# A change to a kernel

A Trainium2 kernel in raw Bass. Each change is traced through the code before it is run; then its result is given, and at the end why.

## The inputs

From the reference program:

~~~python
D_MODEL = 1024
BATCH = 1
SEQ = 256
DEPTH = 1
GLA_HEADS = 4
GLA_DK = 64
GLA_DV = 128
GLA_RANK = 16
GLA_TAU = 16.0
GLA_CHUNK = 64
MOBA_HEADS = 8
MOBA_HD = 64
MOBA_BLOCK = 256
MOBA_TOPK = 3
MOBA_QCHUNK = 64
ROPE_THETA = 10000.0
MIX_WIDTH = GLA_HEADS * GLA_DV + MOBA_HEADS * MOBA_HD
IN_SPLITS = (GLA_HEADS * GLA_DK, GLA_HEADS * GLA_DK, GLA_HEADS * GLA_DV, GLA_HEADS * GLA_DV,
             GLA_RANK, MOBA_HEADS * MOBA_HD, MOBA_HEADS * MOBA_HD, MOBA_HEADS * MOBA_HD)
IN_WIDTH = sum(IN_SPLITS)
PEER_HEADS = 8
PEER_NKEYS = 128
PEER_N = PEER_NKEYS * PEER_NKEYS
PEER_QDIM = 256
PEER_TOPK = 16
PEER_TOKCHUNK = 128
EPS = 1e-6
DEPTH_2 = 2
PLE_DIM = 256
BLOCK = 128
SB_HEADS = 8
SB_DIM = 64
SB_WIDTH = SB_HEADS * SB_DIM
HG_HEADS = 4
HG_DK = 128
HG_DV = 128
HG_QK = HG_HEADS * HG_DK
HG_V = HG_HEADS * HG_DV
HG_CHUNK = 64
AB_SPLITS = [SB_WIDTH] * 3 + [HG_QK] * 2 + [HG_V] * 2
AB_IN = sum(AB_SPLITS)
AB_OUT = SB_WIDTH + HG_V
SW_HEADS = 16
SW_KV_HEADS = 4
def setup_inputs(seed=0):
    out = dict(first_inputs(seed))
    for name, value in second_inputs(seed + 1).items():
        if name != "x":
            out[name + "_2"] = value
    return out
def setup_inputs(seed=0):
    import zlib
    import numpy as np
    out = dict(_drawn_inputs(seed))
    spreads = {}
    factors = {'gla_b_alpha': 2.838,
     'gla_out_norm_w': 4.944,
     'moba_q_norm_w': 8.0,
     'moba_k_norm_w': 8.0,
     'mix_scale': 5.554,
     'norm2_w': 25.589,
     'mix_norm_2': 3.925,
     'hg_out_norm_2': 7.07,
     'q_norm_2': 8.0,
     'k_norm_2': 8.0,
     'sinks_2': 64.0,
     'ffn_norm_2': 3.456,
     'ffn_conv_b_2': 3.612,
     'ple_norm_2': 64.0,
     'rel_bias_2': 4.992}
    for name, (base, spread) in spreads.items():
        noise = np.random.default_rng([zlib.crc32(name.encode()), seed]).standard_normal(out[name].shape)
        drawn = base * np.exp(spread * noise) if base else spread * noise
        out[name] = __import__('jax').numpy.asarray(drawn.astype(out[name].dtype))
    for name, factor in factors.items():
        out[name] = (out[name] * factor).astype(out[name].dtype)
    return out
~~~

## The kernel

This version passes the check below. Parts that the changes do not touch are left out, as marked.

~~~python
from contextlib import ExitStack
import numpy as np
import concourse.bass as bass
from concourse import mybir
F32 = mybir.dt.float32
F32R = mybir.dt.float32r
U32 = mybir.dt.uint32
ALU = mybir.AluOpType
ACT = mybir.ActivationFunctionType
AX = mybir.AxisListType.X
P = 128
D = 1024
S = 256
TT = S // P
KC = D // P
EPS = 1e-6
NEG = -1e30
GH, GDK, GDV, GRANK, CH = 4, 64, 128, 16, 64
HD = 64
# ... lines 20 to 23 left out
FT = DFF // P
LEVELS = [1, 2, 4, 8, 16, 32]
BANK = 512
PLAN = [("vecs", 1), ("norm0_0", 2), ("norm0_1", 2), ("win", 2), ("gr", 1), ("conv", 1), ("relb", 1),
        ("win_1", 1), ("alpha", 1), ("win_1b", 1), ("win_2", 2), ("gla_cum", 2), ("gla_dec", 1), ("win_3", 4), ("win_5", 1), ("gla_T", 2), ("mb_T", 4), ("win_5b", 1),
# ... lines 29 to 42 stand in the diff
PLAN += [("cout", 3), ("norm6_0", 2), ("cout_last", 1), ("norm6_1", 2), ("up1", FT),
         ("down1_0", 2), ("norm7_0", 2), ("down1_1", 2), ("pT1", 1), ("gate1_first", 1), ("norm7_1", 2), ("gate1_mid", 1),
         ("proj1_0", 2), ("gate1", 2), ("proj1_1", 2)]
J, N = {}, {}
_at = 0
for _name, _n in PLAN:
    J[_name], N[_name] = _at, _n
    _at += _n
END = {k: J[k] + N[k] for k in J}
# ... lines 52 to 69 left out
def shape_constants():
# ... lines 71 to 73 left out
    cols, at = [], {}
# ... lines 75 to 85 left out
    half = HD // 2
# ... lines 87 to 109 left out
def build(nc, a, out, at):
    ctx = ExitStack()
    with ctx:
        sems = {}
        def sem(name):
            if name not in sems:
                sems[name] = ctx.enter_context(nc.semaphore(name))
            return sems[name]
        def sb(name, shape, dt=F32):
            return ctx.enter_context(nc.sbuf_tensor(name, shape, dt))
        SLOT, HALF = 4096, 2048
        O_RAW, O_HI, O_LO, O_SCR, O_XN, O_X, O_T, O_PROJ, O_A, O_B, O_END = np.cumsum(
# ... lines 122 to 126 left out
        RAW = place("weights_raw", [P, 2 * SLOT], O_RAW)
# ... lines 128 to 131 left out
        XN = place("x_norm", [P, TT, D], O_XN)
        X = place("x_res", [P, TT, D], O_X)
        T = place("work_t", [P, KC * S], O_T)
        XHI = place("x_normT_hi", [P, KC, S], O_T, F32R)
        XN_PLE = place("x_norm_ple", [P, TT, D], O_SCR)
        XLO = place("x_normT_lo", [P, KC, S], O_B + 2048, F32R)
        PROJ = place("proj", [P, 7168], O_PROJ)
# ... lines 139 to 143 left out
        A = place("work_a", [P, 4096], O_A)
# ... lines 145 to 147 left out
        C = sb("consts", [P, sum(n for _, n in at.values())])
        VEC = sb("vec_cols", [P, 72])
        CONV = sb("conv_cols", [P, 2, 4 * 2 * FT])
        GAIN = sb("gain_rows", [P, 2 * GDV + 4 * HD])
        ALB = sb("alpha_bias", [P, GH * GDK])
        SINK = sb("sink_rows", [P, SWH])
        SS = sb("stats", [P, 120])
        PS = ctx.enter_context(nc.psum_tensor("ps", [P, 8, BANK], F32))
        def const(name):
            o, n = at[name]
            return C[:, o:o + n]
        ident, cum, suf, incl, ones = (const(n) for n in ("ident", "cum", "suf", "incl", "ones"))
        causal_add = const("causal_add")
# ... lines 161 to 166 stand in the diff
        QK_GAIN = [GAIN[:, 2 * GDV + n * HD:2 * GDV + (n + 1) * HD] for n in range(4)]
        proj_in = PROJ[:, 0:6144].rearrange("p (t n) -> p t n", t=TT)
        proj_ab = PROJ[:, 0:7168].rearrange("p (t n) -> p t n", t=TT)
        proj_c = PROJ[:, 0:3072].rearrange("p (t n) -> p t n", t=TT)
# ... lines 171 to 175 left out
        PT = A[:, 2048:4096].rearrange("p (b t) -> p b t", t=P)
        def window_weights(u, b, n=1):
            o = b % 8 * P
            cols = proj_c[:, b // 8, o:o + n * P] if u % 2 else A[:, 2048 + o:2048 + o + n * P]
# ... lines 180 to 193 left out
        gG, gE = (A[:, n:n + 512] for n in (2048, 2560))
# ... lines 195 to 257 left out
        GATE = A[:, 2048:4096].rearrange("p (t n) -> p t n", t=TT)
# ... lines 259 to 261 left out
        pe_done, evac_done = sem("pe_done"), sem("evac_done")
# ... lines 263 to 265 left out
        xn_ready = [sem(f"xn_ready{t}") for t in range(TT)]
# ... lines 267 to 277 left out
        RING = 4
# ... lines 279 to 305 left out
        for name, n, h, src in PIECES:
# ... lines 307 to 313 left out
            if name.startswith("down"):
                w.used = (sem("down_used"), (FP - 1) * int(name[-1]) + n + 1) if n < FP - 1 else (pe_done, END[name + "_1"])
# ... lines 316 to 333 left out
        def split_lo(eng, name, n):
            w = pieces[name, n]
            eng.wait_ge(raw_loaded[w.h], w.landed)
            eng.wait_ge(hi_ready[w.h], w.count)
            eng.tensor_tensor(w.lo[:, :], w.raw[:, :], w.hi[:, :].bitcast(F32), ALU.subtract).then_inc(lo_ready[w.h], 1)
# ... lines 339 to 345 left out
        def _(sp):
# ... lines 347 to 351 left out
            def load(name, n):
                w = pieces[name, n]
                free(name, n)
                sp.dma_start(part(w.raw, w.src.shape[1]), w.src).then_inc(raw_loaded[w.h], 16)
            sp.dma_start(C[:, 0:P], a["c_small"][:, 0:P]).then_inc(sem("ident_loaded"), 16)
            for t in range(TT):
                sp.dma_start(X[:, t, :], a["x"][0, t * P:(t + 1) * P, :]).then_inc(sem(f"x_loaded{t}"), 16)
# ... lines 359 to 374 left out
            for dst, src in ((LB_GAIN, a["gla_out_norm_w"]), (HG_GAIN, a["hg_out_norm_2"]), (QK_GAIN[0], a["moba_q_norm_w"]),
                             (QK_GAIN[1], a["moba_k_norm_w"]), (QK_GAIN[2], a["q_norm_2"]), (QK_GAIN[3], a["k_norm_2"]),
                             (ALB[:, :], a["gla_b_alpha"]), (SINK[:, :], a["sinks_2"])):
                sp.dma_start(dst, src[0].partition_broadcast(P)).then_inc(sem("gain_loaded"), 16)
# ... lines 379 to 383 left out
            sp.wait_ge(evac_done, END["relb"])
            sp.dma_start(bias_scratch.rearrange("h (t u) -> h t u", u=PER),
                         BROW[:, 0:PER].unsqueeze(1).broadcast_to([SWH, P, PER])).then_inc(sem("bias_written"), 16)
            sp.wait_ge(pe_done, END["gla_A"])
# ... lines 388 to 391 left out
            sp.wait_ge(evac_done, END["mb_O1"])
# ... lines 393 to 405 left out
            sp.wait_ge(pe_done, END["hg_L5"])
# ... lines 407 to 409 left out
            def ffn_loads(l):
                def load_up(h, col):
                    src = up_w[l].rearrange("(c p) (g n) -> p c g n", p=P, g=2)
                    dst = RAW[:, h * HALF:(h + 1) * HALF].rearrange("p (c g n) -> p c g n", c=KC, g=2)
                    for g in range(2):
                        sp.dma_start(dst[:, :, g, :], src[:, :, g, bass.ds(col, P)]).then_inc(raw_loaded[h], 16)
# ... lines 416 to 443 left out
            sp.wait_ge(pe_done, END["proj0_1"])
# ... lines 445 to 450 left out
            for t in range(TT):
                sp.wait_ge(sem("ple_added"), 2 * TT + 2 * t + 2)
                sp.dma_start(out[0, t * P:(t + 1) * P, :], X[:, t, :]).then_inc(sem("out_written"), 16)
            sp.wait_ge(sem("out_written"), 16 * TT)
        @block.gpsimd
        def _(pool):
            def split(name, n):
                w = pieces[name, n]
                pool.wait_ge(raw_loaded[w.h], w.landed)
                pool.wait_ge(hi_ready[w.h], w.count)
                for c0 in range(0, HALF, BANK):
                    c = slice(c0, c0 + BANK)
                    ins = pool.tensor_tensor(w.lo[:, c], w.raw[:, c], w.hi[:, c].bitcast(F32), ALU.subtract)
                ins.then_inc(lo_ready[w.h], 1)
# ... lines 465 to 477 left out
            pool.wait_ge(pe_done, END["gla_T"])
# ... lines 479 to 562 left out
        def _(act):
# ... lines 564 to 569 left out
            def root(dst, src, n):
                root_no[0] += 1
                act.wait_ge(sem("sumsq_ready"), root_no[0])
                nc.scalar.activation(dst, src, ACT.Sqrt, bias=eps_col, scale=1.0 / n).then_inc(rstd, 1)
            def x_hi(j, col=None, pairs=PAIRS, jobs=(0, 1, 2, 3)):
                for n in jobs:
                    m = pairs[n]
                    act.wait_ge(pe_done, j + n + 1)
                    if col is None:
                        ins = act.copy(XHI[:, 2 * m:2 * m + 2, :], PS[:, (j + n) % 8, :].rearrange("p (c t) -> p c t", c=2))
                    for c in range(0 if col is None else 2):
                        f = 2 * m + c
                        ins = nc.scalar.activation(XHI[:, f, :], PS[:, (j + n) % 8, c * S:(c + 1) * S], ACT.Copy,
                                                   scale=VEC[:, col + f:col + f + 1])
# ... lines 584 to 590 stand in the diff
                norm_no[t] += 1
                act.wait_ge(*first)
                nc.scalar.activation(xn[:, t, 0:BANK], X[:, t, 0:BANK], ACT.Square,
                                     accum_out=SS[:, 96 + 2 * t:97 + 2 * t]).then_inc(sem("squares"), 1)
                act.wait_ge(*second)
                nc.scalar.activation(xn[:, t, BANK:D], X[:, t, BANK:D], ACT.Square,
                                     accum_out=SS[:, 97 + 2 * t:98 + 2 * t]).then_inc(sem("squares"), 1)
                act.wait_ge(sem("squares"), 2 * root_of - 1)
                nc.scalar.activation(SS[:, 100 + t:101 + t], SS[:, 96 + 2 * t:97 + 2 * t], ACT.Identity, bias=eps_col,
                                     scale=1.0 / D).then_inc(sem("half_mean"), 1)
                act.wait_ge(sem("squares"), 2 * root_of)
# ... lines 602 to 608 stand in the diff
                    cols = slice(m * BANK, (m + 1) * BANK)
                    nc.scalar.activation(xn[:, t, cols], X[:, t, cols], ACT.Copy, scale=SS[:, 2 + t:3 + t]).then_inc(xn_ready[t], 1)
            def added(job):
                return (evac_done, job + 1)
            def norm_hi(k, t):
                for half in range(2):
                    j = J[f"norm{k}_{t}"] + half
                    act.wait_ge(pe_done, j + 1)
                    for c in range(4):
                        f = 4 * half + c
                        col = NORM_COL[k] + f
                        ins = nc.scalar.activation(XHI[:, f, t * P:(t + 1) * P], PS[:, j % 8, c * P:(c + 1) * P], ACT.Copy,
                                                   scale=VEC[:, col:col + 1])
                    ins.then_inc(sem("norm_hi_ready"), 1)
            def split(name, n):
                split_hi(act, act.copy, name, n)
            eps_col = SS[:, 95:96]
            rows = [("norm1_w", 8), ("mix_norm_2", 16), ("ffn_norm_2", 16), ("ple_norm_2", 16), ("mix_scale", 8), ("norm2_w", 8)]
            r = 0
            for name, n in rows:
                act.dma_start(VROW[r:r + n, :], a[name].rearrange("l (c p) -> (l c) p", p=P)).then_inc(sem("vec_loaded"), 16)
                r += n
# ... lines 631 to 640 stand in the diff
                split("win", p)
            act.wait_ge(sem("g_abs"), 1)
            link(nc.scalar.activation(gE, gE, ACT.Exp, scale=-1.0))
            nc.scalar.activation(gE, gE, ACT.Ln, bias=1.0).then_inc(sem("g_log"), 1)
            def moba_root(n):
                root(SS[:, 56 + 16 * n:72 + 16 * n], SS[:, 8 + 16 * n:24 + 16 * n], HD)
# ... lines 647 to 651 left out
            act.wait_ge(evac_done, END["gla_cum"])
            nc.scalar.activation(gE, gB_, ACT.Exp).then_inc(sem("g_exp"), 1)
            nc.scalar.activation(gB_, gB_, ACT.Exp, scale=-1.0).then_inc(sem("g_exp"), 1)
            nc.scalar.activation(gS, gS, ACT.Exp).then_inc(sem("g_exp"), 1)
            act.wait_ge(evac_done, END["gla_dec"])
# ... lines 657 to 663 left out
            def exp_unit(t, sink=None):
                u, cols = att_no[0], (t + 1) * P
# ... lines 666 to 674 left out
            def weights_out(j, t, u=None):
                for m in range(2 * (t + 1)):
                    act.wait_ge(pe_done, j + m + 1)
                    act.wait_ge(evac_done, j + m)
                    dst = PT[:, 4 * m:4 * m + 4, :] if u is None else window_weights(u, 4 * m, 4)
                    act.copy(dst, PS[:, (j + m) % 8, :].rearrange("p (b t) -> p b t", b=4)).then_inc(evac_done, 1)
# ... lines 681 to 714 left out
            def weights(u, q, b):
# ... lines 716 to 720 left out
                for k in range(4):
                    ins = nc.scalar.activation(r_wt[:, b % 2, k:k + 1], r_act[:, b % 2, k:k + 1], ACT.Copy,
                                               scale=r_gate[:, q, 4 * b + k:4 * b + k + 1])
                ins.then_inc(sem("weights_ready"), 1)
            def diag(u, b, wait=True):
                act.wait_ge(sem("weights_ready"), u * 4 + (b + 1))
                if wait:
# ... lines 728 to 731 left out
            def act_unit(u, q, first=False, last=False):
                if not last:
                    gate_exp(u + 1)
                for b in range(4):
                    weights(u, q, b)
                    diag(u, b, wait=not (first and b < 2))
# ... lines 738 to 747 left out
            norm_hi(2, 0)
            act_unit(UNITS - 1, 1, last=True)
            act.wait_ge(sem("rows_summed"), 4 * UNITS - 3)
            for p in halves(0):
                split("ab", p)
# ... lines 753 to 760 stand in the diff
            for n, (z, t) in enumerate(((ZL0, L0), (Z1, L1))):
                act.wait_ge(sem("sb_z"), 4 + 2 * n)
                nc.scalar.activation(t, z, ACT.Abs).then_inc(sem("sb_abs"), 1)
            for n, t in enumerate((L0, L1)):
                act.wait_ge(sem("sb_abs"), n + 1)
                nc.scalar.activation(t, t, ACT.Exp, scale=-1.0).then_inc(sem("sb_expabs"), 1)
# ... lines 767 to 772 left out
            nc.scalar.activation(hKK, hf, ACT.Sigmoid, scale=-1.0).then_inc(sem("h_sig"), 1)
# ... lines 774 to 777 left out
            act.wait_ge(evac_done, END["ab_3"])
            nc.scalar.activation(hq, hq, ACT.Silu).then_inc(sem("h_silu"), 1)
            act.wait_ge(evac_done, END["sb_C"])
            nc.scalar.activation(Z0, Z0, ACT.Exp).then_inc(sem("sb_exp"), 1)
            nc.scalar.activation(Z1, Z1, ACT.Exp).then_inc(sem("sb_exp"), 1)
            act.wait_ge(evac_done, END["hg_B"])
            nc.scalar.activation(hT0, hBT, ACT.Exp).then_inc(sem("h_bexp"), 1)
            for n, L in enumerate(LEVELS):
                if n == 3:
                    act.wait_ge(evac_done, END["hg_suf"])
                    nc.scalar.activation(hSF, hSF, ACT.Exp).then_inc(sem("h_sufexp"), 1)
                    act.wait_ge(evac_done, END["ab_6b"])
# ... lines 790 to 793 left out
                nc.scalar.activation(e[:, :, 0:L], e[:, :, 0:L], ACT.Exp, scale=-1.0).then_inc(sem("h_relexp"), 1)
# ... lines 795 to 797 left out
            def act_ffn(l, k, name):
# ... lines 799 to 802 left out
                def step(i, tiles, more):
# ... lines 804 to 806 left out
                    for q in range(tiles):
                        act.wait_ge(pe_done, i * RING + (j0 + q + 1))
                        for g in range(2):
                            ins = nc.scalar.activation(CT[:, q, g * S:(g + 1) * S], PS[:, (j0 + q) % 8, g * S:(g + 1) * S], ACT.Identity,
                                                       bias=CONV[:, l, bass.ds(i * RING + (3 * 2 * FT + g * FT + q), 1)],
                                                       scale=CONV[:, l, bass.ds(i * RING + (2 * 2 * FT + g * FT + q), 1)])
# ... lines 813 to 829 left out
                    split(f"down{l}", n)
            def gate_sigmoid(l, n, t):
# ... lines 832 to 838 stand in the diff
                norm_root(k, 0, added(J[f"down{l}_0"]), added(J[f"down{l}_0"] + 1))
                for p in range(1, 3):
                    split(f"gate{l}", p)
                norm_hi(k, 0)
                split(f"proj{l}", 0)
                norm_root(k, 1, added(J[f"down{l}_1"]), added(J[f"down{l}_1"] + 1))
# ... lines 845 to 848 left out
                if l == 0:
                    sqrt_table()
                    norm_root(5, 0, (sem("ple_added"), 1), (sem("ple_added"), 2))
                gate_sigmoid(l, 0, 1)
                if l == 0:
                    for p in range(2):
                        split("c", p)
# ... lines 856 to 866 stand in the diff
                for t in range(TT):
                    root(*window_stats(block, t)[::-1], HD)
# ... lines 869 to 885 left out
        def _(v):
            own, counts = [0], {}
            def step(ins, s=None, wait=True):
# ... lines 889 to 891 left out
                if wait:
                    v.wait_ge(sem(s), counts[s])
            def bank(j):
                v.wait_ge(pe_done, j + 1)
                return PS[:, j % 8, :]
            def freed(ins, j, wait=False):
                ins.then_inc(evac_done, 1)
                if wait:
                    v.wait_ge(evac_done, j + 1)
            def bc(ap, n, axis=2):
                x = ap.unsqueeze(axis)
                shape = list(x.shape)
                shape[axis] = n
                return x.broadcast_to(shape)
            norm_no = [0]
            def reciprocal_root(dst, src):
                norm_no[0] += 1
                v.wait_ge(sem("root_done"), norm_no[0])
                step(nc.vector.reciprocal(dst, src))
            def transposed(j, n, dst, col=None):
                for m in range(n):
                    src = bank(j + m)[:, :].rearrange("p (c t) -> p c t", c=2)
# ... lines 914 to 919 left out
            def key_pairs(j, n, dst):
                for m in range(n):
                    src = bank(j + m).rearrange("p (c t) -> p c t", c=2)
# ... lines 923 to 928 left out
            def x_lo(j, col=None, pairs=PAIRS):
                v.wait_ge(evac_done, j)
                for n, m in enumerate(pairs):
                    src = bank(j + n)
# ... lines 933 to 944 left out
            rstd_no, norm_hi_no = [0], [0]
            def norm_rstd(t):
                rstd_no[0] += 1
                v.wait_ge(sem("norm_root"), rstd_no[0])
                nc.vector.reciprocal(SS[:, 2 + t:3 + t], SS[:, 2 + t:3 + t]).then_inc(sem("norm_rstd"), 1)
            def norm_lo(k, t):
                v.wait_ge(evac_done, J[f"norm{k}_{t}"])
                for half in range(2):
                    j = J[f"norm{k}_{t}"] + half
                    src = bank(j)
                    norm_hi_no[0] += 1
                    v.wait_ge(sem("norm_hi_ready"), norm_hi_no[0])
                    for c in range(4):
                        f = 4 * half + c
                        col = NORM_COL[k] + f
                        ins = nc.vector.scalar_tensor_tensor(out=XLO[:, f, t * P:(t + 1) * P], in0=src[:, c * P:(c + 1) * P],
                                                             scalar=VEC[:, col:col + 1],
                                                             in1=XHI[:, f, t * P:(t + 1) * P].bitcast(F32),
                                                             op0=ALU.mult, op1=ALU.subtract)
                    freed(ins, j)
            def evac_cols(name, n, dst, behind=None, order=None, between={}):
                for m in range(n):
# ... lines 967 to 973 stand in the diff
                        for p in {"c": halves(m + 2)[1:], "ab": halves(m + 2)[:1], "win": halves(m + 2)}[name]:
                            split_lo(v, name, p)
# ... lines 976 to 982 left out
            def residual_norm(k, name):
                for n in range(2):
                    residual(tile_job(name, n, 0), 0, n)
                norm_rstd(0)
                residual(tile_job(name, 0, 1), 1, 0)
                norm_lo(k, 0)
                residual(tile_job(name, 1, 1), 1, 1)
                norm_rstd(1)
# ... lines 991 to 1004 stand in the diff
            def early_tables():
                freed(nc.vector.tensor_copy(GRT, bank(J["gr"])[0:GRANK, 0:S]), J["gr"])
                freed(nc.vector.tensor_copy(CONV[:, :, :], bank(J["conv"])[:, 0:8 * 2 * FT].rearrange("p (l n) -> p l n", l=2)),
                      J["conv"])
                v.wait_ge(sem("rel_loaded"), 48)
                freed(nc.vector.tensor_tensor(BROW, bank(J["relb"])[0:SWH, 0:384], OUTSIDE, ALU.add), J["relb"], wait=True)
                v.wait_ge(sem("const_loaded"), 16)
                v.wait_ge(sem("gain_loaded"), 16 * 8)
            half = HD // 2
            def head_norms(view, n, ss, rs, gain, rope=False, ready=None, waiting=None, between=None):
# ... lines 1015 to 1022 left out
                for t in range(TT):
# ... lines 1024 to 1033 left out
                    step(nc.vector.tensor_tensor(x1c, x1, cos, ALU.mult), wait=False)
                    step(nc.vector.tensor_tensor(x2s, x2, sin, ALU.mult), wait=False)
                    step(nc.vector.tensor_tensor(x2c, x2, cos, ALU.mult), wait=False)
                    step(nc.vector.tensor_tensor(x1s, x1, sin, ALU.mult))
                    step(nc.vector.tensor_tensor(x1, x1c, x2s, ALU.subtract), wait=False)
                    step(nc.vector.tensor_tensor(x2, x2c, x1s, ALU.add))
                    if between and t == 0:
                        between()
            def heads_of(proj, c0, n):
                return proj[:, :, c0:c0 + n * HD].rearrange("p t (h n) -> p t h n", n=HD)
            def moba_qk(n, **fill):
# ... lines 1045 to 1053 stand in the diff
                step(nc.vector.scalar_tensor_tensor(out=gG, in0=gG, scalar=0.0, in1=gE, op0=ALU.min, op1=ALU.subtract))
                step(nc.vector.tensor_scalar(gG, gG, 1.0 / 16.0, None, ALU.mult), "g_ready")
            def gla_sums():
                freed(nc.vector.tensor_copy(gB_, bank(J["gla_cum"])), J["gla_cum"])
                freed(nc.vector.tensor_copy(gS, bank(J["gla_cum"] + 1)), J["gla_cum"] + 1)
                freed(nc.vector.tensor_copy(gDECR, bank(J["gla_dec"])[:, 0:8]), J["gla_dec"], wait=True)
# ... lines 1060 to 1062 left out
            def head_norm(first_job, gates, dst, between=None):
                for t in range(TT):
                    freed(nc.vector.tensor_copy(OUTN[:, t], bank(first_job + t)), first_job + t, True)
                    step(nc.vector.tensor_tensor(SQ[:, t], OUTN[:, t], OUTN[:, t], ALU.mult), wait=(t == 1))
# ... lines 1067 to 1075 left out
            def logits(j, t, add, sink=None):
                u, cols = att_no[0], (t + 1) * P
# ... lines 1078 to 1081 left out
                for m in range(8 // per):
                    src = bank(j + m).rearrange("p (h s) -> p h s", h=per)
# ... lines 1084 to 1092 left out
            def attended(u, jo, t, dst, sinks=None):
# ... lines 1094 to 1106 left out
                src = bank(jo).rearrange("p (h n) -> p h n", h=8)
# ... lines 1108 to 1167 left out
            v.wait_ge(pe_done, END["norm1_0"])
            step(nc.vector.tensor_tensor(XN[:, 0], XN[:, 0], N2W, ALU.mult))
            ROUTE_COUNT = [1, 3, 7, 9, 12, 13, 15, 16, 18, 20, 21, 22, 23]
            def route_stage(n, u, q, early=False):
# ... lines 1172 to 1190 left out
                elif n == 4:
# ... lines 1192 to 1194 left out
                    nc.vector.tensor_tensor(cand, bc(r_sv[:, 0], TOPK), bc(r_sv[:, 1], TOPK, 1),
                                            ALU.add).then_inc(sem("route_step"), 1)
# ... lines 1197 to 1218 left out
                elif n == 12:
                    nc.vector.tensor_reduce(R[:, 892:924], hot, AX, ALU.add).then_inc(sem("route_step"), 1)
                elif n == 13:
                    nc.vector.scalar_tensor_tensor(out=r_idx[:, q], in0=r_i[:, 0], scalar=float(NKEYS), in1=r_i[:, 1],
                                                   op0=ALU.mult, op1=ALU.add).then_inc(sem("idx_ready"), 1)
                elif n == 14:
                    v.sem_clear(sem("gate_step"))
                    v.wait_ge(sem("gate_exp"), u + 1)
                    nc.vector.tensor_reduce(r_sum, r_e, AX, ALU.add).then_inc(sem("gate_step"), 1)
# ... lines 1228 to 1272 left out
            def scores(m):
                j = score_job(m)
                freed(nc.vector.tensor_copy(SCORE[:, m * BANK:(m + 1) * BANK], bank(j)), j, wait=True)
# ... lines 1276 to 1310 left out
            norm_rstd(0)
            vec_unit(UNITS - 2, 0, start=False)
            norm_lo(2, 0)
            vec_unit(UNITS - 1, 1, finish=False, start=False)
            v.wait_ge(sem("rows_summed"), 4 * UNITS - 1)
            for p in halves(0):
# ... lines 1317 to 1323 stand in the diff
            def h_log_f():
                v.wait_ge(sem("h_log"), 1)
# ... lines 1326 to 1330 left out
            def relative(n):
                L, bt, e, _, _ = level(n)
                ref = bt[:, :, L - 1:L].broadcast_to([P, 4 * S // (2 * L), 2 * L])
                step(nc.vector.tensor_tensor(e, bt, ref, ALU.subtract), "h_rel")
            def operands(n):
                L, _, e, qv, kv = level(n)
# ... lines 1337 to 1345 left out
            def sb_heads():
                transposed(J["sb_T"], 2, SQT)
                key_pairs(J["sb_T"] + 2, 2, KZT)
            def sb_logits():
                at_add = at["before_add"][0]
                for m in range(6):
                    j = J["sb_Z"] + m
                    heads, cols = (2, S) if m < 4 else (4, P)
                    add = bc(C[:, at_add:at_add + cols], heads, 1)
                    z, src = (x.rearrange("p (h t) -> p h t", h=heads) for x in (A[:, m * BANK:(m + 1) * BANK], bank(j)))
                    freed(nc.vector.scalar_tensor_tensor(out=z, in0=src, scalar=HD ** -0.5, in1=add, op0=ALU.mult, op1=ALU.add), j, True)
                    v.sem_inc(sem("sb_z"))
            def sb_softplus():
# ... lines 1359 to 1361 left out
            def sb_later():
# ... lines 1363 to 1366 left out
            def hg_columns():
# ... lines 1368 to 1372 left out
            def hg_states():
                hdec = hT0.rearrange("p (h c i) -> p h c i", h=4, c=4)
                v.wait_ge(sem("h_bexp"), 1)
                for c in range(3):
# ... lines 1377 to 1380 left out
                    for h in range(4 if c else 0):
                        ins = nc.vector.scalar_tensor_tensor(out=ST[:, c, h], in0=ST[:, c - 1, h],
                                                             scalar=hdec[:, h, c, CH - 1:CH], in1=new[:, h],
                                                             op0=ALU.mult, op1=ALU.add)
                    if c:
                        freed(ins, j, True)
            def h_gates():
# ... lines 1388 to 1394 stand in the diff
            for t in range(TT):
                j = J["sb_O"] + t
                freed(nc.vector.tensor_copy(XN[:, t, 0:512], bank(j)), j)
# ... lines 1398 to 1457 left out
            def ple_add(l, t):
                for m in range(2):
# ... lines 1460 to 1463 left out
                    nc.vector.tensor_tensor(d, d, g, ALU.add).then_inc(sem("ple_added"), 1)
            def vec_ple(l, k):
# ... lines 1466 to 1473 left out
                src = bank(j).rearrange("p (c t) -> p c t", c=2)
                step(nc.vector.tensor_copy(PHI[:, :, :], src))
                freed(nc.vector.tensor_tensor(PLO[:, :, :], src, PHI[:, :, :].bitcast(F32), ALU.subtract), j)
                split_lo(v, f"gate{l}", 3)
                norm_lo(k, 1)
                ple_add(l, 0)
                if l == 0:
                    norm_rstd(0)
                    split_lo(v, "c", 1)
# ... lines 1483 to 1490 stand in the diff
                n = SWKV if block == 2 else 8
                x = proj_c[:, t, 512 * block:512 * block + n * HD].rearrange("p (h n) -> p h n", n=HD)
# ... lines 1493 to 1495 left out
                step(nc.vector.tensor_reduce(ss, sq, AX, ALU.add), "sumsq_ready")
                reciprocal_root(rs, rs)
                step(nc.vector.tensor_tensor(x, x, bc(rs, HD), ALU.mult))
                step(nc.vector.tensor_tensor(x, x, bc(QK_GAIN[3 if block == 2 else 2], n, 1), ALU.mult), ready)
                return x
# ... lines 1501 to 1512 stand in the diff
            for p in halves(2):
                split_lo(v, "c", p)
# ... lines 1515 to 1517 left out
            key_pairs(J["sw_K"], 2, KZT)
# ... lines 1519 to 1553 left out
        def _(pe):
            def bank(j):
                if j >= 8:
                    pe.wait_ge(evac_done, j - 7)
                return PS[:, j % 8, :]
# ... lines 1559 to 1563 left out
            def mixed_T(k, attended, recurrences):
                if k:
                    pe.wait_ge(evac_done, attended)
                for n, m in enumerate(MIX_PAIRS[k]):
                    if n == (2 if k else 0) and recurrences:
                        pe.wait_ge(sem("mixed"), TT * recurrences)
                    if k == 0 and n == 2:
                        pe.wait_ge(evac_done, attended)
# ... lines 1572 to 1581 stand in the diff
                pe.matmul(o, x[0], w[1], start=False, stop=False)
                return pe.matmul(o, x[1], w[0], start=False, stop=last)
            def xs(c, rows):
# ... lines 1585 to 1589 left out
            def dense_tile(name, n, t, x_ready=(None, None), between=None):
                j = tile_job(name, n, t)
                b = bank(j)
                for half in range(2):
                    if half and between:
                        between()
                    if x_ready[half] is not None:
                        pe.wait_ge(evac_done, x_ready[half])
                    hi, lo = split_weights(name, 2 * n + half, 4)
                    for c in range(4):
                        f = 4 * half + c
                        ins = product(b, xs(f, slice(t * P, (t + 1) * P)), (hi[:, c, :], lo[:, c, :]), f == 0, f == KC - 1)
                ins.then_inc(pe_done, 1)
            def normed(k, t):
                return J[f"norm{k}_{t}"] + 1, J[f"norm{k}_{t}"] + 2
# ... lines 1605 to 1618 left out
            pe.transpose(PS[:, J["vecs"], 0:72], VROW[0:72, :], ident[0:72, 0:72]).then_inc(pe_done, 1)
# ... lines 1620 to 1636 left out
            pe.wait_ge(evac_done, END["gr"])
# ... lines 1638 to 1683 left out
            def logits(j, t, pair, variant, queries=QT):
                cols = (t + 1) * P
# ... lines 1686 to 1719 left out
            pe.wait_ge(evac_done, END["mb_T"])
            for t in range(TT):
                moba_logits(t)
            pe.wait_ge(evac_done, END["gla_T"])
# ... lines 1724 to 1741 left out
            pe.wait_ge(evac_done, END["norm1_1"])
# ... lines 1743 to 1776 left out
            for t in range(TT):
# ... lines 1778 to 1783 left out
                if t:
                    norm_T(2, 0)
                    sum_rows(UNITS - 2, t)
# ... lines 1787 to 1794 stand in the diff
            pe.wait_ge(evac_done, END["ab_1"])
            qk_T(J["sb_T"], columns(proj_ab, 0, 8))
            dense_tile("ab", 2, 1)
            pe.wait_ge(evac_done, END["sb_T"])
# ... lines 1799 to 1812 left out
            dense_tile("ab", 5, 0)
# ... lines 1814 to 1822 left out
            dense_tile("ab", 5, 1)
            dense_tile("ab", 6, 0)
# ... lines 1825 to 1839 left out
            dense_tile("ab", 6, 1)
# ... lines 1841 to 1851 left out
            pe.wait_ge(evac_done, END["hg_T"])
# ... lines 1853 to 1878 left out
            def ffn(l, k, ple):
                pe.wait_ge(evac_done, END[f"norm{k}_1"])
# ... lines 1881 to 1895 left out
                def down_tile(n, t):
# ... lines 1897 to 1900 left out
                    for r in range(2):
                        c = 2 * n + r
                        for m in range(2):
                            cols = slice(m * BANK, (m + 1) * BANK)
# ... lines 1905 to 1919 left out
            def ple(l, k):
# ... lines 1921 to 1925 left out
                def proj(t):
                    hi, lo = split_weights(f"proj{l}", 0, 2)
                    pe.wait_ge(evac_done, END[f"pT{l}"])
                    rows = slice(t * P, (t + 1) * P)
                    for m in range(2):
                        cols = slice(m * BANK, (m + 1) * BANK)
# ... lines 1932 to 1936 left out
                dense_tile(f"gate{l}", 0, 1, normed(k, 1))
                dense_tile(f"gate{l}", 1, 1)
                if l == 0:
                    norm_T(5, 0)
# ... lines 1941 to 1948 stand in the diff
            for m in range(2):
                transposes(J["sw_K"] + m, [KDUP[:, t, 2 * m + c].rearrange("p d n -> p (d n)") for c in range(2) for t in range(TT)])
            dense_tile("c", 2, 0)
# ... lines 1952 to 1954 left out
            def window_logits(u):
                t, g = u % 2, u // 2
                pe.wait_ge(evac_done, END[f"sw_Q{g}"])
# ... lines 1958 to 1965 left out
            def window_mixed(g, j):
                pe.wait_ge(evac_done, END[f"sw_O{2 * g + 1}"])
# ... lines 1968 to 2010 left out
~~~

## The check

Each version is built for the chip and then run in the instruction-level simulator with its race detector on. The run must end, and the outputs must be finite and agree with the reference within bounds. A version can fail by a data race, a semaphore race, a deadlock, NaN or inf, wrong values, a read of memory that it has not written, or a refusal by the build. The simulator fills memory that was never written with NaN and refuses most reads of bytes that still belong to an earlier tile.

## Change 1, to the kernel above

~~~diff
--- before.py
+++ after.py
@@ -29,14 +29,14 @@
         ("mb_L0", 2), ("mb_L1", 4), ("gla_A", 2), ("mb_P0", 2), ("gla_U", 3), ("mb_O0", 1), ("mb_P1", 4), ("gla_O", 2), ("mb_O1", 1),
         ("mix0", 4), ("wout", 3), ("norm1_0", 2), ("wout_last", 1), ("subk", 4), ("norm1_1", 2), ("query", 3), ("score", 1), ("query_rest", 5), ("score_rest", 7),
         ("peer_0", 2), ("norm2_0", 2), ("peer_1", 2),
-        ("ab_0", 1), ("norm2_1", 2), ("ab_0b", 1), ("ab_1", 2), ("ab_2", 1), ("sb_T", 4), ("ab_2b", 1), ("sb_Z", 6), ("ab_3", 2),
+        ("norm2_1", 2), ("ab_0", 2), ("ab_1", 2), ("ab_2", 1), ("sb_T", 4), ("ab_2b", 1), ("sb_Z", 6), ("ab_3", 2),
         ("ab_4", 2), ("ab_5", 1), ("sb_C", 6), ("ab_5b", 1), ("ab_6", 1), ("hg_B", 2), ("hg_T", 4), ("ab_6b", 1), ("hg_suf", 2),
         ("sb_O", 2), ("hg_D", 2), ("hg_L0", 2), ("hg_L1", 2), ("hg_L2", 2), ("hg_U", 3), ("hg_L3", 2), ("hg_L4", 2), ("hg_L5", 2),
         ("hg_O", 2),
         ("mix1", 4), ("about", 3), ("norm3_0", 2), ("about_last", 1), ("norm3_1", 2), ("up0", FT),
         ("down0_0", 2), ("norm4_0", 2), ("down0_1", 2), ("pT0", 1), ("gate0_first", 1), ("norm4_1", 2), ("gate0_mid", 1),
         ("proj0_0", 2), ("gate0", 2), ("norm5_0", 2), ("proj0_1", 2),
-        ("c_first", 1), ("norm5_1", 2), ("c", 3), ("sw_K", 2), ("c_2", 1), ("sw_Q0", 2), ("c_2b", 1),
+        ("norm5_1", 2), ("c_first", 1), ("c", 3), ("sw_K", 2), ("c_2", 1), ("sw_Q0", 2), ("c_2b", 1),
         ("sw_L0", 2), ("sw_Q1", 2), ("sw_L1", 4), ("sw_P0", 2), ("sw_O0", 1), ("sw_L2", 2), ("sw_P1", 4), ("sw_L3", 4),
         ("sw_P2", 2), ("sw_O1", 1), ("sw_O2", 1), ("sw_P3", 4), ("mix2", 2), ("sw_O3", 1), ("mix2b", 2)]
 SW_UNITS = 4
@@ -161,6 +161,9 @@
         zeros = causal_add[:, 0:P]
         NORM_COL = {0: 0, 1: 64, 2: 8, 3: 24, 4: 40, 5: 16, 6: 32, 7: 48}
         MIX_COL = {0: 56, 1: None, 2: None}
+        LATE = (0, 2, 4, 5, 7)
+        def root_col(t):
+            return SS[:, 2 + t:3 + t]
         PAIRS = (0, 1, 2, 3)
         MIX_PAIRS = {0: PAIRS, 1: PAIRS, 2: PAIRS}
         LB_GAIN, HG_GAIN = GAIN[:, 0:GDV], GAIN[:, GDV:2 * GDV]
@@ -584,7 +587,7 @@
                     ins.then_inc(sem("x_hi_ready"), 1)
             def sqrt_table():
                 nc.scalar.activation(SS[:, 94:95], eps_col, ACT.Sqrt)
-            norm_no = [0, 0]
+            norm_no, roots = [0, 0], {}
             def norm_root(k, t, first, second):
                 xn = XN_PLE if k in (4, 7) else XN
                 root_of = 2 * norm_no[t] + t + 1
@@ -602,7 +605,8 @@
                 act.wait_ge(sem("half_mean"), root_of)
                 nc.scalar.activation(SS[:, 2 + t:3 + t], SS[:, 97 + 2 * t:98 + 2 * t], ACT.Sqrt, bias=SS[:, 100 + t:101 + t],
                                      scale=1.0 / D).then_inc(sem("norm_root"), 1)
-                if k == 0:
+                roots[k, t] = root_of
+                if k in LATE:
                     return
                 act.wait_ge(sem("norm_rstd"), root_of)
                 for m in range(2):
@@ -631,10 +635,10 @@
             act.wait_ge(sem("eps_ready"), 1)
             sqrt_table()
             for t in range(TT):
-                norm_root(0, t, (sem(f"x_loaded{t}"), 16), (sem(f"x_loaded{t}"), 16))
-            for t in range(TT):
                 split("win", t)
                 norm_hi(0, t)
+            for t in range(TT):
+                norm_root(0, t, (sem(f"x_loaded{t}"), 16), (sem(f"x_loaded{t}"), 16))
             act.wait_ge(sem("gr_loaded"), 32)
             act.copy(W_GR_HI[:, :], SCR[:, 2048:2048 + KC * GRANK]).then_inc(sem("gr_hi_ready"), 1)
             for p in range(2, 6):
@@ -753,8 +757,8 @@
             sqrt_table()
             act.wait_ge(sem("rows_summed"), 4 * UNITS - 2)
             split("ab", 2)
+            norm_hi(2, 1)
             norm_root(2, 1, added(J["peer_1"]), added(J["peer_1"] + 1))
-            norm_hi(2, 1)
             for p in range(3, 10):
                 split("ab", p)
             hq, hf, hg = proj_ab[:, :, 1536:2048], proj_ab[:, :, 2048:2560], proj_ab[:, :, 3072:3584]
@@ -832,7 +836,9 @@
                 j = tile_job(f"gate{l}", n, t)
                 act.wait_ge(pe_done, j + 1)
                 act.wait_ge(evac_done, j)
-                nc.scalar.activation(GATE[:, t, n * BANK:(n + 1) * BANK], PS[:, j % 8, :], ACT.Sigmoid).then_inc(evac_done, 1)
+                act.wait_ge(sem("norm_rstd"), roots[4 + 3 * l, t])
+                nc.scalar.activation(GATE[:, t, n * BANK:(n + 1) * BANK], PS[:, j % 8, :], ACT.Sigmoid,
+                                     scale=root_col(t)).then_inc(evac_done, 1)
             def act_ple(l, k):
                 sqrt_table()
                 split(f"gate{l}", 0)
@@ -856,11 +862,11 @@
                 gate_sigmoid(l, 1, 1)
                 if l == 0:
                     norm_hi(5, 0)
-                    for p in range(2, 4):
-                        split("c", p)
+                    split("c", 2)
                     sqrt_table()
+                    norm_hi(5, 1)
                     norm_root(5, 1, (sem("ple_added"), 3), (sem("ple_added"), 4))
-                    norm_hi(5, 1)
+                    split("c", 3)
             act_ffn(0, 3, "about")
             act_ple(0, 4)
             def window_roots(block):
@@ -967,7 +973,7 @@
                     for t in range(TT):
                         c = order[m] if order else m
                         j = tile_job(name, m, t)
-                        freed(nc.vector.tensor_copy(dst[:, t, c * BANK:(c + 1) * BANK], bank(j)), j)
+                        freed(nc.vector.tensor_scalar(dst[:, t, c * BANK:(c + 1) * BANK], bank(j), root_col(t), None, ALU.mult), j)
                         if (m, t) in between:
                             between[m, t]()
                     if m + 2 < n and (name, m + 2) not in (("win", 3), ("win", 5)):
@@ -991,14 +997,11 @@
             step(nc.vector.memset(SS[:, 95:96], EPS), "eps_ready")
             freed(nc.vector.tensor_copy(VEC[:, :], bank(J["vecs"])[:, 0:72]), J["vecs"], wait=True)
             for t in range(TT):
-                norm_rstd(t)
-                v.wait_ge(sem("norm_rstd"), t + 1)
-                for m in range(2):
-                    cols = slice(m * BANK, (m + 1) * BANK)
-                    nc.vector.tensor_scalar(XN[:, t, cols], X[:, t, cols], SS[:, 2 + t:3 + t], None, ALU.mult).then_inc(xn_ready[t], 1)
-            for t in range(TT):
                 split_lo(v, "win", t)
                 norm_lo(0, t)
+            for t in range(TT):
+                norm_rstd(t)
+            v.wait_ge(sem("norm_rstd"), rstd_no[0])
             v.wait_ge(sem("gr_hi_ready"), 1)
             nc.vector.tensor_tensor(W_GR_LO[:, :], SCR[:, 2048:2048 + KC * GRANK], W_GR_HI[:, :].bitcast(F32),
                                     ALU.subtract).then_inc(sem("gr_lo_ready"), 1)
@@ -1045,9 +1048,11 @@
                 head_norms(heads_of(proj_in, 1536 + 512 * n, 8), 8, SS[:, 8 + 16 * n:24 + 16 * n],
                            SS[:, 56 + 16 * n:72 + 16 * n], QK_GAIN[n], rope=True, **fill)
             def gla_gate():
-                g2 = gG.rearrange("p (t n) -> p t n", t=TT)
-                freed(nc.vector.tensor_tensor(g2, bank(J["alpha"]).rearrange("p (t n) -> p t n", t=TT),
-                                              bc(ALB[:, :], TT, 1), ALU.add), J["alpha"], wait=True)
+                g2, src = (x.rearrange("p (t n) -> p t n", t=TT) for x in (gG, bank(J["alpha"])))
+                for t in range(TT):
+                    ins = nc.vector.scalar_tensor_tensor(out=g2[:, t], in0=src[:, t], scalar=root_col(t), in1=ALB[:, :],
+                                                         op0=ALU.mult, op1=ALU.add)
+                freed(ins, J["alpha"], wait=True)
                 step(nc.vector.scalar_tensor_tensor(out=gE, in0=gG, scalar=-1.0, in1=gG, op0=ALU.mult, op1=ALU.max), "g_abs")
             def gla_log_gate():
                 v.wait_ge(sem("g_log"), 1)
@@ -1317,7 +1322,9 @@
                 split_lo(v, "ab", p)
             for m in range(2):
                 residual(J["peer_1"] + m, 1, m)
+            norm_lo(2, 1)
             norm_rstd(1)
+            v.wait_ge(sem("norm_rstd"), rstd_no[0])
             hq, hf, hi, hg = (proj_ab[:, :, 1536 + 512 * n:2048 + 512 * n] for n in range(4))
             def h_abs():
                 step(nc.vector.scalar_tensor_tensor(out=hLN, in0=hf, scalar=-1.0, in1=hf, op0=ALU.mult, op1=ALU.max), "h_abs")
@@ -1388,7 +1395,7 @@
                 h_abs()
                 sb_logits()
             evac_cols("ab", 7, proj_ab, {2: h_gates, 5: h_log_f}, AB_ORDER,
-                      {(0, 0): lambda: norm_lo(2, 1), (2, 0): sb_heads, (3, 1): sb_softplus, (5, 0): sb_later, (6, 0): hg_columns})
+                      {(2, 0): sb_heads, (3, 1): sb_softplus, (5, 0): sb_later, (6, 0): hg_columns})
             for t in range(TT):
                 j = J["hg_suf"] + t
                 freed(nc.vector.tensor_copy(hSF[:, t], bank(j)), j)
@@ -1483,8 +1490,9 @@
                     norm_lo(5, 0)
                 ple_add(l, 1)
                 if l == 0:
+                    norm_lo(5, 1)
                     norm_rstd(1)
-                    split_lo(v, "c", 3)
+                    v.wait_ge(sem("norm_rstd"), rstd_no[0])
             vec_ffn(0, 3, "about")
             vec_ple(0, 4)
             def window_norm(block, t, ready=None):
@@ -1501,12 +1509,12 @@
             def window_columns(m, t):
                 j = tile_job("c", m, t)
                 c = C_ORDER[m]
-                freed(nc.vector.tensor_copy(proj_c[:, t, c * BANK:(c + 1) * BANK], bank(j)), j, wait=True)
+                freed(nc.vector.tensor_scalar(proj_c[:, t, c * BANK:(c + 1) * BANK], bank(j), root_col(t), None, ALU.mult), j, wait=True)
             def window_keys(t):
                 keys = window_norm(2, t)
                 step(nc.vector.tensor_copy(KDUP[:, t], bc(keys, 2)), "keys_ready")
             window_columns(0, 0)
-            norm_lo(5, 1)
+            split_lo(v, "c", 3)
             window_keys(0)
             window_columns(0, 1)
             window_keys(1)
@@ -1572,10 +1580,17 @@
                     transposes(J[f"mix{k}"] + n, [XN[:, t, (2 * m + c) * P:(2 * m + c + 1) * P] for c in range(2) for t in range(TT)])
             xn_no = [0, 0]
             def norm_T(k, t):
-                xn = XN_PLE if k in (4, 7) else XN
+                xn = X if k in LATE else XN
                 for half in range(2):
-                    xn_no[t] += 1
-                    pe.wait_ge(xn_ready[t], xn_no[t])
+                    if k == 0:
+                        pe.wait_ge(sem(f"x_loaded{t}"), 16)
+                    elif k == 5:
+                        pe.wait_ge(sem("ple_added"), 2 * t + half + 1)
+                    elif k in LATE:
+                        pe.wait_ge(evac_done, J[{2: "peer", 4: "down0", 7: "down1"}[k] + f"_{t}"] + half + 1)
+                    else:
+                        xn_no[t] += 1
+                        pe.wait_ge(xn_ready[t], xn_no[t])
                     transposes(J[f"norm{k}_{t}"] + half, [xn[:, t, (4 * half + c) * P:(4 * half + c + 1) * P] for c in range(4)])
             def product(o, x, w, first, last):
                 pe.matmul(o, x[0], w[0], start=first, stop=False)
@@ -1787,8 +1802,7 @@
                     sum_rows(UNITS - 1, t)
                 for acc in accs:
                     pe.matmul(acc[:, 0:P], zeros, ident, start=False, stop=True, skip_group_check=True).then_inc(pe_done, 1)
-            dense_tile("ab", 0, 0, normed(2, 0))
-            norm_T(2, 1)
+            dense_tile("ab", 0, 0, normed(2, 0), lambda: norm_T(2, 1))
             dense_tile("ab", 0, 1, normed(2, 1))
             dense_chunk("ab", 1)
             dense_tile("ab", 2, 0)
@@ -1941,8 +1955,7 @@
                 proj(1)
             ffn(0, 3, 4)
             ple(0, 4)
-            dense_tile("c", 0, 0, normed(5, 0))
-            norm_T(5, 1)
+            dense_tile("c", 0, 0, normed(5, 0), lambda: norm_T(5, 1))
             dense_tile("c", 0, 1, normed(5, 1))
             dense_chunk("c", 1)
             pe.wait_ge(sem("keys_ready"), TT)
~~~

### Trace

1. The diff, hunk by hunk.
- PLAN: `norm2_1` moves before `ab_0` (now 2 jobs), and `norm5_1` before `c_first`. This renumbers PSUM banks and `pe_done`/`evac_done` values.
- `LATE` and `root_col(t)` = `SS[:, 2+t]` are new.
- ACT: `norm_root` returns early for k in LATE and records `roots`. For k=0, 2 and 5 (t=1), `norm_hi` moves ahead of `norm_root`. `gate_sigmoid` gains a `norm_rstd` wait and a scale.
- DVE: `evac_cols`, `gla_gate` and `window_columns` scale by `root_col`. For k=0 the XN scaling with its `xn_ready` increments goes, and `norm_lo(0,t)` now precedes `norm_rstd`. `norm_lo(2,1)` and `norm_lo(5,1)` move up, and `split_lo c 3` moves down.
- PE: `norm_T` transposes raw X for LATE, waiting on `x_loaded`, `ple_added` or `evac_done`. Two `norm_T` calls move between halves of a dense tile.

2. Algebra. The transposed x times a per-column gain, multiplied by the weights, is linear in the row factor 1/rms. It may therefore be applied at evacuation. The low-rank gate path passes through GRT unscaled and is scaled in `gla_gate` before `ALB` is added. The sigmoid applies its scale before the function. Values agree wherever the printed evacuations are the consumers.

3. Operand legality. `tensor_scalar` and `scalar_tensor_tensor` take one PSUM tensor input each here, and the scalar is a [P,1] SBUF pointer. ACT `scale=root_col(t)` is a per-partition pointer. In `gla_gate`, `ALB` is in SBUF and only `src` is in PSUM. These are legal.

4. Counts for `norm_rstd`. `root_of = 2*norm_no[t]+t+1` is evaluated before the increment, giving 1, 2 for k=0 and 3, 4 for k=1. DVE issues rstd in the order t0, t1 for each k, so `rstd_no[0]` is 2 at the first new wait. The values match.

5. Could a later norm overwrite `root_col` under a reader? `gate_sigmoid(0,*,0)` reads column 2. `norm_root(5,0)` waits `ple_added` 1 and 2, which follow the t=0 gates. The gates at t=1 read column 3, which `norm_root(5,1)` writes only after `ple_added` 3 and 4. The ab reads precede the residual of `about`, on which norm 3 waits through `added`. No collision appears in the printed lines.

6. Could moving `norm_T(5,1)` between the halves deadlock? The dense tile first takes `bank(c_first)`, which waits for the job 7 earlier plus one, older than `norm5_1`. Its first half needs `normed(5,0)[0]` and c piece 0. Next, `norm_T(5,1)` waits `ple_added` 3 and 4. DVE supplies both in `ple_add(l,1)`, after `norm_lo(5,0)`, and then runs `norm_lo(5,1)`, fed by ACT's `norm_hi(5,1)`. ACT reaches that after `split("c", 2)`. `pe_done` still rises in job order, because the tile increments only at its end. For k=2 the chain is the same with `evac_done` of `peer_1`. No cycle is visible, though the free-slot lines for the c pieces are left out.

7. Does a writer of X pass an unfinished reader? `ple_add` writes X after the gates. The gates need the PE transposes and, through the new wait in `gate_sigmoid`, `norm_rstd`, hence the squares that read X. The gates' own `evac_done` increments, which `ple_add` waits for, close the ACT side for k=4.

8. The removed k=0 block on DVE. It held these lines: `norm_rstd(t)`, `v.wait_ge(sem("norm_rstd"), t + 1)`, and two `tensor_scalar(...).then_inc(xn_ready[t], 1)`. They stood after `freed(nc.vector.tensor_copy(VEC[:, :], bank(J["vecs"])[:, 0:72]), J["vecs"], wait=True)`. `xn_ready` thus carried a second fact to PE: VEC had been written. PE's `pe_done` then carried that fact to ACT. What carries it now?

9. The new k=0 path by number.
- PE: `vecs` is job 0 and raises `pe_done` to 1. `norm_T(0,0)` now waits only `pe.wait_ge(sem("x_loaded0"), 16)`. Its first half is job 1, in bank 1, and raises `pe_done` to 2. `bank(j)` waits on evacuation only for j >= 8.
- ACT: the sequence is `eps_ready`, `sqrt_table()`, `split("win", 0)`, `norm_hi(0, 0)`. In it, `act.wait_ge(pe_done, j + 1)` with j=1 waits for 2. The next instruction reads `scale=VEC[:, 0:1]`, since `NORM_COL[0]` is 0.
- DVE: VEC is written after `pe_done` >= 1, and the copy's own increment is of `evac_done`.

10. Is there another edge from the VEC write to that ACT read? `eps_ready` is raised by the memset that stands before the VEC copy on DVE, so it announces nothing about VEC. `norm_hi` has no `evac_done` wait. Formerly ACT's `norm_root(0,t)` also waited on `norm_rstd`, raised by DVE after the copy; it now comes after `norm_hi`. `split("win", 0)` is the first weight piece, and its printed counterpart in `split_lo` waits only on the load and on `hi_ready`. The body of `split_hi` is left out, as are PE lines 1620 to 1636; neither shows an edge here. `pe_done` = 2 only says that PE finished two jobs, not that DVE emptied bank 0.

11. Timing. The DVE copy of 72 PSUM columns and PE's four transposes both start once job 0 ends and may overlap. ACT may also be held by the weight load, so the copy often comes first in time. Nothing makes it so, because the Trainium skill describes engines as independent streams ordered only through semaphores. A race check on ordering would see a DVE write and an ACT read of VEC[:, 0:8] unordered.

12. Does DVE's own `norm_lo(0,0)` suffer the same? It reads VEC on DVE after `freed(..., wait=True)`, which waits `evac_done` 1. That read is ordered, so only ACT's is exposed. Later `norm_hi` calls follow much later DVE work and are covered: for k=2, PE's `evac_done` wait on peer jobs implies the VEC copy.

13. Forecast: the algebra, counts and queue orders hold in the printed lines. Removing `xn_ready` from norm 0 drops the only printed order between the VEC copy and ACT's first scaled read. This is met early and is present on every schedule as a missing edge. A data race on VEC is expected; a stale or never-written read would be its symptom if ACT came first. The remaining doubt is a wait in the left-out lines of `split_hi` or PE.

Verdict before the run: it fails with a data race (chance of passing: 20 in 100).

### Result

The version failed with a data race.

~~~text
RaceCondition: Single-core race (core 0)
READ(vec_cols) without proper synchronization with prior op WRITE(vec_cols) which is DVE instruction #2, but this READ is only synchronized with DVE instructions through #1.
Prior Instruction I-3063 : DVE TensorCopy wait:S[pe_done]>=1 out=[dt.float32@vec_cols_set:[[72, 128], [1, 72]]] in=[dt.float32@ps_set:[[4096, 128], [1, 72]]]  update:S[evac_done]++1
Current Instruction I-1459 : ACT Activation wait:S[pe_done]>=2 out=[dt.float32r@x_normT_hi_57_set:[[2048, 128], [1, 128]]] in=[dt.float32@ps_set+512:[[4096, 128], [1, 128]], 0, dt.float32@vec_cols_set:[[72, 128], [1, 1]], 0] func=ActivationFunctionType.Copy 
~~~

## Trying a fix

Step 10 found this fault. ACT's `norm_hi(0, 0)` waits `pe_done` >= 2 and reads `vec_cols`, which DVE instruction #2 writes; the wait on `eps_ready` covers DVE only through #1. ACT needs `evac_done` >= 1 once, before both early `norm_hi` calls.

~~~diff
--- before.py
+++ after.py
@@ -635,4 +635,5 @@
             act.wait_ge(sem("eps_ready"), 1)
             sqrt_table()
+            act.wait_ge(evac_done, END["vecs"])
             for t in range(TT):
                 split("win", t)
~~~

`END["vecs"]` is 1, and the first increment of `evac_done` comes from the VEC copy, so the wait orders every later VEC read on ACT. The copy needs job 0 and the loads that ACT issued earlier, nothing behind the new wait, so no cycle arises. No count or space changes. The remaining risk is a second missing edge in the moved `norm2_1` or `norm5_1` work, partly in left-out lines; the printed orders there hold. Chance of passing: 80 in 100.

The patched version passed the check.

The run confirms that the wait closes the reported race and that the moved `norm2_1` and `norm5_1` work brings no second fault in the simulator; the patched version was not run on a chip. The patch cures the fault and keeps the change whole. It gives up any overlap of `split("win", 0)` with the VEC copy; by the printed order the wait could also stand between that split and `norm_hi(0, 0)`, a placement that was not run.

## Why change 1 failed

In the kernel before the change, DVE scaled XN after the copy's `wait=True` and raised `xn_ready`. PE waited on that before its transposes, so `pe_done` carried the VEC write to ACT.

The deciding rule, from the Trainium skill, is that engines run independently and only semaphores order them. On a chip, ACT could read unwritten or old gains; the weight load may hide it (not run).

The trace in hindsight. Steps 8 to 10 decided it: the removed `xn_ready` chain, then job 1, `pe_done` 2 and `eps_ready` raised before the copy.

Step 10 is false in "Formerly ACT's `norm_root(0,t)` also waited on `norm_rstd`": for k=0 the old code hit `if k == 0:` and returned before that wait. ACT's only printed protection was `xn_ready` through PE and `pe_done`.

Step 6 is inexact in "waits for the job 7 earlier plus one": `bank(j)` waits for `evac_done` >= j - 7, meaning that job j - 8 is freed, 8 earlier.

Step 12 is too wide in "Later `norm_hi` calls follow much later DVE work and are covered": `norm_hi(0, 1)` waits for `pe_done` 4 and 5, which no printed wait orders after the VEC copy either. The repair stands before the loop over t, so it covers both calls.

Steps 6, 10 and 13 left doubts on unprinted lines. The message settles those of 10 and 13: no edge was hidden there. The pass of the patched version supports step 6's lack of deadlock.

To carry over. When a change removes a producer step and its semaphore, list every earlier write on that engine which the semaphore also announced, and check that each reader on another engine still has a wait covering it, directly or through a third engine.
